# A change to a kernel

A Trainium2 kernel in raw Bass. Each change is traced through the code before it is run; then its result is given, and at the end why.

## The inputs

From the reference program:

~~~python
D_MODEL = 1024
BATCH = 1
SEQ = 256
DEPTH = 2
HEAD_DIM = 64
N_HEADS = D_MODEL // HEAD_DIM
D_FF = 4 * D_MODEL
DECAY_LORA = 64
AAA_LORA = 64
GATE_LORA = 160
N_SHIFT_MIX = 6
BLOCK_Q = 128
N_A_LAYERS = DEPTH // 2
N_B_LAYERS = DEPTH - N_A_LAYERS
NORM_EPS = 1e-6
GN_EPS = 64e-5
N_MIXERS = 2
NEG = -1e30
D_FF_2 = 4 * D_MODEL
RET_HEADS = 4
RET_DK = D_MODEL // RET_HEADS
RET_DV = 2 * RET_DK
RET_CHUNK = 128
RET_THETA = 10000.0
RET_IN = 2 * RET_HEADS * RET_DK + 2 * RET_HEADS * RET_DV
MOBA_HEADS = 8
MOBA_DH = D_MODEL // MOBA_HEADS
MOBA_BLOCK = 256
MOBA_TOPK = 3
MOBA_QCHUNK = 8
ROPE_THETA = 500000.0
ROPE_DIM = MOBA_DH // 4
MOBA_IN = 3 * MOBA_HEADS * MOBA_DH
_drawn_inputs = setup_inputs
def setup_inputs(seed=0):
    out = dict(first_inputs(seed))
    for name, value in second_inputs(seed + 1).items():
        if name != "x":
            out[name + "_2"] = value
    return out
def setup_inputs(seed=0):
    import zlib
    import numpy as np
    out = dict(_drawn_inputs(seed))
    spreads = {}
    factors = {'rwkv_w1': 8.0,
     'rwkv_w2': 8.0,
     'rwkv_a0': 2.977,
     'rwkv_a1': 3.052,
     'rwkv_a2': 3.171,
     'rwkv_k_k': 4.025,
     'rwkv_lnx_w': 2.787,
     'rwkv_lnx_b': 5.155,
     'kv_norm_g': 2.99,
     'k_norm_g': 5.84,
     'attn_norm_g': 5.918,
     'q_norm_g': 6.089,
     'ln_mlp_post_1_2': 2.787,
     'ln_mix_post_1_2': 2.904}
    for name, (base, spread) in spreads.items():
        noise = np.random.default_rng([zlib.crc32(name.encode()), seed]).standard_normal(out[name].shape)
        drawn = base * np.exp(spread * noise) if base else spread * noise
        out[name] = __import__('jax').numpy.asarray(drawn.astype(out[name].dtype))
    for name, factor in factors.items():
        out[name] = (out[name] * factor).astype(out[name].dtype)
    return out
~~~

## The kernel

This version passes the check below. Parts that the changes do not touch are left out, as marked.

~~~python
from contextlib import ExitStack
import numpy as np
import concourse.bass as bass
from concourse import mybir
F32 = mybir.dt.float32
F32R = mybir.dt.float32r
ACT = mybir.ActivationFunctionType
ALU = mybir.AluOpType
AXX = mybir.AxisListType.X
P = 128
D = 1024
T = 256
FF = 4096
MT = T // P
KT = D // P
RAW_RING, SPLIT_RING = 4, 2
UK, UN = 4, 512
# ... lines 18 to 123 left out
def build(nc, a, out):
    with ExitStack() as ctx:
        def sb(name, shape, dt=F32):
            return ctx.enter_context(nc.sbuf_tensor(name, shape, dt))
        def sem(name):
            return ctx.enter_context(nc.semaphore(name))
        X = sb("X", [P, MT, D])
        raw = sb("raw", [P, RAW_RING, UK, UN])
        whi = sb("whi", [P, SPLIT_RING, UK, UN], F32R)
        wlo = sb("wlo", [P, SPLIT_RING, UK, UN], F32R)
# ... lines 134 to 145 left out
        psum = [ctx.enter_context(nc.psum_tensor(f"bank{i}", [P, 512], F32)) for i in range(8)]
# ... lines 147 to 154 left out
        def gain(name, k):
            i = VECS.index(name)
# ... lines 157 to 159 left out
        norm_ss = small[:, 18:22].rearrange("p (m n) -> p m n", m=2)
        norm_ms, norm_rstd = small[:, 2:4], small[:, 4:6]
        norm_sd = small[:, 6:8]
        post_ss = small[:, 8:12].rearrange("p (m n) -> p m n", m=2)
        post_ms, post_sd, post_rstd = small[:, 12:14], small[:, 14:16], small[:, 16:18]
        eps_col = small[:, 22:23]
        norm_v, norm_w = small[:, 24:26], small[:, 26:28]
        bonus = small[:, 32:64]
        state_scale = small[:, 64:72]
# ... lines 169 to 174 stand in the diff
        XM = [at(6144, KT, T), at(4096, KT, T)]
        XA = at(14592, KT, T)
        w1s, a1s, g1s = at(8192, KT, LORA), at(8704, KT, LORA), at(9216, KT, GATE)
        w2s, a2s, g2a, g2b = at(10496, D), at(11520, D), at(12544, D), at(13568, D)
        QUARTER = GATE - P
        rT, kT, V, G = at(14592, KT, T), at(16640, KT, T), at(18688, MT, D), at(20736, MT, D)
        tw, ta, sga, sgb = at(22784, T), at(23040, T), at(23296, T), at(23552, T)
# ... lines 182 to 189 left out
        Y = at(0, MT, D)
# ... lines 191 to 193 left out
        M2 = [at(14592, 4, 3, P), raw[:, 2].rearrange("p k n -> p (k n)")[:, UN:4 * UN].rearrange(
            "p (h b t) -> p h b t", h=4, b=3)]
        KB = at(9264, 4, P)
        W = at(9264, D)
# ... lines 198 to 202 left out
        BONUS = raw[:, 2].rearrange("p k (a t) -> p (k a) t", a=2)
        YQS = [raw[:, 2, 0], raw[:, 2, 0]] + [at(10496, UN)] * 2
        LNROW = raw[:, 3].rearrange("p (i k) n -> p i (k n)", i=2)
        ones, mids = at(24064, P), small[:, 104:120].unsqueeze(2)
        SPREAD = at(23040, KT, P)
        fK, fKP, fV, fQ = at(0, KT, T), at(8240, NH, T), at(12336, MT, D), at(14384, KT, T)
# ... lines 209 to 213 left out
        fO, fCAUSAL = at(22192, MT, D), at(7200, 384)
        rDEC, rCOS, rSIN = at(0, RET_H, T), at(1024, T), at(1280, T)
        rQ, rK = at(1536, RET_H, 2, T), at(7168, RET_H, 2, T)
        rV, rG = at(9216, MT, 2 * D), at(13312, MT, 2 * D)
        rA, rB = [at(17408 + 512 * i, 2, T) for i in range(2)], [at(18432 + 512 * i, 2, T) for i in range(2)]
        rPT = [at(o, 384) for o in (19456, 19840, 17408, 17792)]
        RET_BANK = [4, 6, 4, 6]
        POST = at(20224, 2, D)
        PTMP = at(22272, 2, MT, UN)
        mQ, mCOS, mSIN, mSWAP, mCAUSAL = at(0, KT, T), at(2048, T), at(2304, T), at(2560, ROPE), at(2592, 384)
        mTMP, mTMP2 = at(2976, 2, T), at(3488, 2, T)
        mK, mV = at(7168, KT, T), at(9216, MT, D)
        mRB = at(4000, T)
# ... lines 227 to 232 stand in the diff
        x_in = [sem(f"x_in{i}") for i in range(4)]
        ident_in, const_in, vecs_in, lora_in = sem("ident_in"), sem("const_in"), sem("vecs_in"), sem("lora_in")
        lnrow_in, fox_in, ret_in, moba_in = sem("lnrow_in"), sem("fox_in"), sem("ret_in"), sem("moba_in")
        post_in, out_done = sem("post_in"), sem("out_done")
        ss_done, ms_done, sd_done, rstd_done, xn_ready = (sem(n) for n in (
            "ss_done", "ms_done", "sd_done", "rstd_done", "xn_ready"))
        xn_act = sem("xn_act")
        turned, turned_hi, turned_lo, hT_ready = sem("turned"), sem("turned_hi"), sem("turned_lo"), sem("hT_ready")
        residual, eps_ready = sem("residual"), sem("eps_ready")
        row_ready, half_done = sem("row_ready"), sem("half_done")
        pss_done, pms_done, psd_done, ptmp_done = (sem(n) for n in (
            "pss_done", "pms_done", "psd_done", "ptmp_done"))
        up_done, up_low, up_sum, square_done, h_hi, h_lo = (sem(n) for n in (
            "up_done", "up_low", "up_sum", "square_done", "h_hi", "h_lo"))
        dve_step, pool_step = sem("dve_step"), sem("pool_step")
        first_mixed, first_hi, first_lo, mixed, mix_hi, mix_lo, lora1, lora1_act, lora2, lora2_read = (sem(n) for n in (
            "first_mixed", "first_hi", "first_lo", "mixed", "mix_hi", "mix_lo", "lora1", "lora1_act", "lora2", "lora2_read"))
        lw_ready, centred, exps_ready, sq_ready, sums_ready, sums_ms, sums_sd, rn_ready, rn_spread, spread_read = (
            sem(n) for n in ("lw_ready", "centred", "exps_ready", "sq_ready", "sums_ready", "sums_ms", "sums_sd",
                             "rn_ready", "rn_spread", "spread_read"))
        bonus_prod, bonus_sum, bonus_read, prepared, rho_ready, scale_ready = (sem(n) for n in (
            "bonus_prod", "bonus_sum", "bonus_read", "prepared", "rho_ready", "scale_ready"))
        pair_prod, pair_masked, half_prod, half_ready, inv_prod, inv_doubled, step_prod, doubled = (sem(n) for n in (
            "pair_prod", "pair_masked", "half_prod", "half_ready", "inv_prod", "inv_doubled", "step_prod", "doubled"))
        first_masked, level_masked, bonus_copied, bonus_turned = (sem(n) for n in (
            "first_masked", "level_masked", "bonus_copied", "bonus_turned"))
        beta_prod, beta_ready, turn_prod, ti_ready, tt_ready, corner_prod, corner_ready, p1_prod, p1_ready, \
            t12_prod, t12_ready, t22_ready = (sem(n) for n in (
                "beta_prod", "beta_ready", "turn_prod", "ti_ready", "tt_ready", "corner_prod",
                "corner_ready", "p1_prod", "p1_ready", "t12_prod", "t12_ready", "t22_ready"))
        rhs_prod, rhs_ready, sa_prod, sa_ready, y_prod, y_ready, keys_turned, keys_ready, state_prod, \
            state_ready = (sem(n) for n in (
                "rhs_prod", "rhs_ready", "sa_prod", "sa_ready", "y_prod", "y_ready",
                "keys_turned", "keys_ready", "state_prod", "state_ready"))
        kappa_ready, cleared = sem("kappa_ready"), sem("cleared")
        y_centred, y_squared, gn_ms, gn_sd, y_done, gate_ready = (sem(n) for n in (
            "y_centred", "y_squared", "gn_ms", "gn_sd", "y_done", "gate_ready"))
        wf_hi, wf_lo, f_prod, f_z, f_abs, f_ln, negc_ready, zeroed, bias_in = (sem(n) for n in (
            "wf_hi", "wf_lo", "f_prod", "f_z", "f_abs", "f_ln", "negc_ready", "zeroed", "bias_in"))
        logits, masked, maxed, expd, e_turned, pt_ready, av_prod, att_out = (sem(n) for n in (
            "logits", "masked", "maxed", "expd", "e_turned", "pt_ready", "av_prod", "att_out"))
        rope_swapped, rope_cos, roped = sem("rope_swapped"), sem("rope_cos"), sem("roped")
        rotated, scores, decayed, ret_prod, ret_ss, ret_ms, ret_sd, ret_out = (sem(n) for n in (
            "rotated", "scores", "decayed", "ret_prod", "ret_ss", "ret_ms", "ret_sd", "ret_out"))
        block = ctx.enter_context(nc.Block())
        def raw_full(u):
            return 16 * (u // RAW_RING + 1)
        @block.sync
        def _(sp):
            def load_unit(name, u, row):
                if u >= RAW_RING:
                    sp.wait_ge(lo_done, u - RAW_RING + 1)
                sp.dma_start(raw[:, u % RAW_RING].rearrange("p k n -> p (k n)"), a["w_" + name][row])\
                    .then_inc(raw_landed[u % RAW_RING], 16)
            for q in range(4):
                m, f = q % 2, q // 2
                sp.dma_start(X[:, m, f * UN:(f + 1) * UN], a["x"][:, m, f * UN:(f + 1) * UN]).then_inc(x_in[q], 16)
# ... lines 290 to 298 left out
            for n, dst in (("w2", w2s), ("a2", a2s)):
                for b in range(4):
                    cols, rows = slice(2 * b * P, 2 * (b + 1) * P), slice(b % 2 * LORA, (b % 2 + 1) * LORA)
                    sp.dma_start(dst[rows, cols], a[n][:, cols]).then_inc(lora_in, 16)
            sp.dma_start(g2a[:, :], a["g2a"]).then_inc(lora_in, 16)
            for b in range(4):
                cols = slice(b % 2 * UN, (b % 2 + 1) * UN)
# ... lines 306 to 308 left out
            for name, kt, nn in GEMMS:
                if kt:
                    for i in range(nn * kt // UK):
# ... lines 312 to 321 left out
            for i in range(4):
                m, h = i // 2, i % 2
                sp.wait_ge(residual, 28 + i + 1)
                sp.dma_start(out[0, m * P:(m + 1) * P, h * UN:(h + 1) * UN], X[:, m, h * UN:(h + 1) * UN])\
                    .then_inc(out_done, 16)
            sp.wait_ge(out_done, 64)
        @block.scalar
        def _(act):
            done = [0]
            def hi_unit(u):
                act.wait_ge(raw_landed[u % RAW_RING], raw_full(u))
# ... lines 333 to 338 stand in the diff
                    done[0] += 1
            def square(name, q):
                n, m, f = NORM0[TI[name]], q % 2, q // 2
                if RESIDUALS[name]:
                    act.wait_ge(residual, RESIDUALS[name])
                else:
                    act.wait_ge(x_in[q], 16)
                if q >= 2:
                    act.wait_ge(ss_done, 4 * n + q - 1)
                act.activation(JUNK[:, m], X[:, m, f * UN:(f + 1) * UN], ACT.Square,
                               accum_out=norm_ss[:, m, f:f + 1]).then_inc(ss_done, 1)
            def root(name):
# ... lines 351 to 358 stand in the diff
                    s = slice(f * UN, (f + 1) * UN)
                    act.activation(XN[:, 1, s], X[:, 1, s], ACT.Copy, scale=norm_rstd[:, 1:2]).then_inc(xn_act, 1)
            def fetch(func, i=0):
                act.activation(small[:, i:i + 1], eps_col, func)
            def turn_hi(name, banks=None):
                i = TI[name]
                _, g, kt, _, half = TURNS[i]
                for b in banks or range(kt // 2):
# ... lines 367 to 370 left out
                    if g is None:
                        x = turn_slot(name, b)
                        act.activation(XH[:, x:x + 2], src, ACT.Copy).then_inc(turned_hi, 1)
                        continue
                    for j in range(2):
                        k = 2 * b + j
                        ins = act.activation(XH[:, half * KT + k], src[:, j], ACT.Copy, scale=gain(g, k))
                    ins.then_inc(turned_hi, 1)
            def read_chunk(name, n, put, ahead=False):
                g, kt = CHUNK0[name] + n, dict((q[0], q[1]) for q in GEMMS)[name]
                ue = U0[name] + (n + 1) * kt // UK
                hi_upto(ue + 1)
                act.wait_ge(unit_used, ue)
                if ahead:
                    hi_upto(ue + 2)
                for j in range(2):
                    put(n, j, psum[(g % 2) * 2 + j]).then_inc(acc_read["act"], 1)
            def by_feature(dst):
                return lambda n, j, b: act.activation(
                    dst[:, 4 * n + 2 * j:4 * n + 2 * j + 2], b[:, :].rearrange("p (a t) -> p a t", a=2), ACT.Copy)
            def squared_and_scaled(dst, g):
                def put(n, j, b):
                    k = 4 * n + 2 * j
                    ins = act.activation(fSQ[:, k:k + 2], b[:, :].rearrange("p (a t) -> p a t", a=2), ACT.Square)
                    if n == 1 and j == 1:
                        ins.then_inc(sq_ready, 1)
                    for e in range(2):
                        ins = act.activation(dst[:, k + e], b[:, e * T:(e + 1) * T], ACT.Copy, scale=gain(g, k + e))
                    return ins
                return put
            def by_token_plain(dst):
                return lambda n, j, b: act.activation(dst[:, j, n * UN:(n + 1) * UN], b[:, :], ACT.Copy)
            def by_token(dst, func=ACT.Copy):
                return lambda n, j, b: act.activation(dst[:, j, n * UN:(n + 1) * UN], b[:, :], func,
                                                      scale=norm_rstd[:, j:j + 1])
            def mlp(i, after):
                b, name, t0 = U0[f"mlp{i}"], f"mlp{i}", 4 * MLP_STEPS * i
                def low_half(t):
                    if t % 4 < 3:
                        act.wait_ge(up_done, (t0 + t) // 4 * 3 + t % 4 + 1)
                    else:
                        act.wait_ge(unit_used, b + (t - 3 if t > 3 else 2))
                    if t0 + t >= 4:
                        act.wait_ge(up_sum, t0 + t - 3)
                    act.activation(UPL[:, t % 4], psum[up_bank(t)][:, T:2 * T], ACT.Copy).then_inc(up_low, 1)
                def hidden_hi(t):
                    act.wait_ge(square_done, t0 + t + 1)
                    act.activation(XH[:, KT + t % 8], HID[:, t % 4], ACT.Copy).then_inc(h_hi, 1)
# ... lines 419 to 431 left out
                    hidden_hi(4 * j + 2)
                    hidden_hi(4 * j + 3)
                    if j:
                        hi_upto(ua + 6)
                hi_upto(b + MLP_UNITS)
                if after:
                    hi_upto(b + MLP_UNITS + 1)
# ... lines 439 to 459 stand in the diff
                act.wait_ge(sums_ms, i + 1)
                r = rn if i == 0 else frn
                act.activation(r, r, ACT.Sqrt).then_inc(sums_sd, 1)
            def attention(a0, heads, L, E, PT, name):
                for h in range(heads + 1):
                    if h < heads:
                        act.wait_ge(maxed, a0 + h + 1)
                        if h >= 2:
                            act.wait_ge(e_turned, a0 + h - 1)
                        for m in range(MT):
                            c0, c1 = (0, P) if m == 0 else (P, 3 * P)
                            ins = act.activation(E[:, h % 2, c0:c1], L[:, h % 2, c0:c1], ACT.Exp,
                                                 bias=att_nmax[:, h % 4, m:m + 1],
                                                 accum_out=att_sum[:, h % 16, m:m + 1])
                        ins.then_inc(expd, 1)
                    if h >= 1:
                        g = h - 1
                        act.wait_ge(e_turned, a0 + g + 1)
                        if g >= 2:
                            act.wait_ge(av_prod, a0 + g - 1)
# ... lines 480 to 485 stand in the diff
                for j in range(2):
                    k = 2 * b + j
                    ins = act.activation(hT[:, k], bank_kt(4 + b)[:, j], ACT.Copy, scale=gain("rwkv_norm_g", k))
                ins.then_inc(hT_ready, 1)
            def first_to_hi(b):
# ... lines 491 to 497 stand in the diff
            hi_upto(2)
            for b in range(1, 4):
                first_to_hi(b)
            def mix_to_hi(order, half):
                act.wait_ge(mixed, order)
                act.activation(XH[:, half * KT:(half + 1) * KT], XM[order % 2], ACT.Copy).then_inc(mix_hi, 1)
            hi_upto(3)
# ... lines 505 to 510 left out
            for q, (dst, func) in enumerate(((tw, ACT.Tanh), (ta, ACT.Copy))):
# ... lines 512 to 516 left out
            def low_rank_out(q, dst, bias):
                for b in range(4):
                    act.wait_ge(lora2, 4 * q + b + 1)
                    for j in range(2):
                        ins = act.activation(dst[:, 2 * b + j], bank_kt(4 + b)[:, j], ACT.Sigmoid,
                                             bias=gain(bias, 2 * b + j))
# ... lines 523 to 531 left out
            act.activation(lwT, sT, ACT.Copy, scale=-float(np.exp(-0.5))).then_inc(lw_ready, 1)
# ... lines 533 to 541 left out
            act.activation(E2, Lx, ACT.Exp, scale=-1.0).then_inc(exps_ready, 1)
# ... lines 543 to 563 left out
            def norm_square(r):
                act.wait_ge(y_centred, r + 1)
                act.activation(YQS[r], Y[:, r // 2, (r % 2) * UN:(r % 2 + 1) * UN], ACT.Square).then_inc(y_squared, 1)
            def norm_root(r):
                act.wait_ge(gn_ms, r + 1)
                act.activation(gn_var, gn_var, ACT.Sqrt).then_inc(gn_sd, 1)
# ... lines 570 to 572 left out
            for c in range(2):
# ... lines 574 to 592 left out
                for f in range(2):
                    act.wait_ge(doubled, 10 * c + 8 + f + 1)
                    act.activation(PM[c][HD:P, f], TT_[HD:P, f], ACT.Copy).then_inc(t22_ready, 1)
                for f in range(2):
                    act.wait_ge(t12_prod, 2 * c + f + 1)
                    act.activation(PM[c][0:HD, f], psum[6 + f][0:HD, :].rearrange("p (h s) -> p h s", h=KT),
                                   ACT.Copy, scale=-1.0).then_inc(t12_ready, 1)
                if c == 0:
                    act.wait_ge(bonus_sum, 1)
                    act.activation(rn, psum[7][:, 0:T], ACT.Copy).then_inc(bonus_copied, 1)
                for g in range(4):
                    G_ = 4 * c + g
                    act.wait_ge(rhs_prod, G_ + 1)
                    act.activation(SR[g % 2], psum[4][:, 0:256], ACT.Copy, scale=-1.0).then_inc(rhs_ready, 1)
                    if c == 0 and g == 0:
                        act.wait_ge(bonus_turned, 1)
                        for q in range(2):
                            act.activation(
                                bonus[:, q * NH:(q + 1) * NH].rearrange("p (b j f) -> p j b f", b=2, j=4),
                                psum[7][:, T + q * P:T + (q + 1) * P].rearrange("p (j w) -> p j w", j=4)[:, :, 0:4]
                                .rearrange("p j (b f) -> p j b f", b=2), ACT.Copy).then_inc(bonus_read, 1)
# ... lines 614 to 620 left out
                    act.activation(SA[g % 2], psum[4][:, 256:512], ACT.Copy).then_inc(sa_ready, 1)
                    act.wait_ge(y_prod, G_ + 1)
                    act.activation(Y[:, c, g * 256:(g + 1) * 256], psum[5][:, 0:256], ACT.Copy).then_inc(y_ready, 1)
# ... lines 624 to 649 left out
            act.activation(WFH, wf.rearrange("p k n -> p (k n)"), ACT.Copy).then_inc(wf_hi, 1)
# ... lines 651 to 658 left out
            act.activation(fl[0:NH, :], fl[0:NH, :], ACT.Exp, scale=-1.0).then_inc(f_abs, 1)
            act.wait_ge(f_abs, 2)
            act.activation(fl[0:NH, :], fl[0:NH, :], ACT.Ln, bias=1.0).then_inc(f_ln, 1)
# ... lines 662 to 685 left out
            def head_sums_of_squares(h):
                for m in range(MT):
# ... lines 688 to 690 left out
                    act.activation(JUNK[:, m], psum[RET_BANK[h] + m][:, :], ACT.Square,
                                   accum_out=ret_sums[:, 2 * h + m:2 * h + m + 1]).then_inc(ret_ss, 1)
            def head_root(h):
                act.wait_ge(ret_ms, h + 1)
                act.activation(ret_sums[:, 2 * h:2 * h + 2], ret_sums[:, 2 * h:2 * h + 2], ACT.Sqrt).then_inc(ret_sd, 1)
# ... lines 696 to 739 left out
            fetch(ACT.Exp)
# ... lines 741 to 745 left out
            fetch(ACT.Sqrt)
# ... lines 747 to 754 left out
        def _(dve):
            done = [0]
            steps = [0]
            def step(ins):
                steps[0] += 1
                ins.then_inc(dve_step, 1)
                dve.wait_ge(dve_step, steps[0])
            def lo_unit(u):
# ... lines 763 to 768 stand in the diff
                    done[0] += 1
            def stats(name):
                n = NORM0[TI[name]]
                dve.wait_ge(ss_done, 4 * (n + 1))
                step(dve.tensor_tensor(norm_ms, norm_ss[:, :, 0], norm_ss[:, :, 1], ALU.add))
                last = dve.tensor_scalar(norm_v, norm_ms, 1.0 / D, NORM_EPS, ALU.mult, ALU.add)
                if name in ROOTS:
                    last.then_inc(ms_done, 1)
                    dve.wait_ge(ms_done, ROOTS[name] + 1)
                else:
                    step(last)
                if name in ("mlp0", "mlp1"):
                    last = dve.reciprocal(norm_w, norm_v)
                elif name in ("mlp2", "mlp3"):
                    last = dve.scalar_tensor_tensor(norm_w, norm_v, NORM_EPS, norm_v, ALU.mult, ALU.mult)
                else:
                    if name == "kv":
                        dve.tensor_scalar(norm_w, norm_v, HD * NORM_EPS, None, ALU.mult)
                    dve.wait_ge(sd_done, ROOTS[name] + 1)
                    last = dve.reciprocal(norm_rstd, norm_sd)
# ... lines 789 to 794 stand in the diff
                    dve.tensor_scalar(XN[:, 0, s], X[:, 0, s], norm_rstd[:, 0:1], None, ALU.mult).then_inc(xn_ready, 1)
            def turn_lo(name, banks=None):
                i = TI[name]
                _, g, kt, _, half = TURNS[i]
                for b in banks or range(kt // 2):
                    dve.wait_ge(turned_hi, SPLIT0[i] + b + 1)
                    src = bank_kt(turn_bank(name, b))
                    k = turn_slot(name, b)
                    if g is None:
                        dve.tensor_tensor(XL[:, k:k + 2], src, XH[:, k:k + 2].bitcast(F32), ALU.subtract)\
                            .then_inc(turned_lo, 1)
                        continue
                    for j in range(2):
                        ins = dve.scalar_tensor_tensor(XL[:, k + j], src[:, j], gain(g, 2 * b + j),
                                                       XH[:, k + j].bitcast(F32), ALU.mult, ALU.subtract)
                    ins.then_inc(turned_lo, 1)
            def residual_chunks(name, after):
                for n in range(2):
                    g = CHUNK0[name] + n
                    ue = U0[name] + 3 + n
                    lo_upto(ue + 1)
                    if n:
                        turn_lo(after, (0, 1))
                    dve.wait_ge(unit_used, ue)
                    for m in range(MT):
                        x = X[:, m, n * UN:(n + 1) * UN]
                        dve.tensor_tensor(x, x, psum[(g % 2) * 2 + m][:, :], ALU.add).then_inc(residual, 1)
            def mlp(i, after):
                b, name, t0 = U0[f"mlp{i}"], f"mlp{i}", 4 * MLP_STEPS * i
                def hidden(t):
                    dve.wait_ge(up_low, t0 + t + 1)
                    dve.tensor_tensor(UPZ[:, t % 2], psum[up_bank(t)][:, 0:T], UPL[:, t % 4], ALU.add)\
# ... lines 827 to 830 left out
                def hidden_lo(t):
                    dve.wait_ge(h_hi, t0 + t + 1)
                    dve.tensor_tensor(XL[:, KT + t % 8], HID[:, t % 4], XH[:, KT + t % 8].bitcast(F32), ALU.subtract)\
                        .then_inc(h_lo, 1)
                lo_upto(b + 2)
                for j in range(MLP_STEPS):
# ... lines 837 to 843 left out
                    for f in range(UK):
# ... lines 845 to 850 left out
                if after:
                    for n in range(2):
# ... lines 853 to 855 left out
                        dve.wait_ge(unit_used, b + MLP_UNITS - 1 + n)
                        for m in range(MT):
                            x = X[:, m, n * UN:(n + 1) * UN]
                            dve.scalar_tensor_tensor(x, psum[2 + 2 * n + m][:, :], norm_w[:, m:m + 1], x,
                                                     ALU.mult, ALU.add).then_inc(residual, 1)
                    lo_upto(b + MLP_UNITS + 2)
                    turn_lo(after, (2, 3))
# ... lines 863 to 888 stand in the diff
                dve.tensor_scalar(r, psum[bank][:, 0:T], scale, eps, ALU.mult, ALU.add).then_inc(sums_ms, 1)
            def head_inverses(i):
                r = rn if i == 0 else frn
                dve.wait_ge(sums_sd, i + 1)
                if i == 0:
                    step(dve.tensor_scalar(r, r, 1e-12, None, ALU.max))
                dve.reciprocal(r, r).then_inc(rn_ready, 1)
            def head_sums(i, scale, eps):
                head_means(i, scale, eps)
                head_inverses(i)
            def att_norm(a0, g, dh, O):
# ... lines 900 to 903 left out
                step(dve.reciprocal(s, s))
# ... lines 905 to 911 left out
            def attention(a0, heads, scale, L, CAUSAL, dh, O, name):
                per = 512 // (MT * dh)
                for h in range(heads + 4):
                    if h < heads:
# ... lines 916 to 918 left out
                        dve.scalar_tensor_tensor(L[:, h % 2], psum[h % 2][:, 0:384], scale, CAUSAL,
                                                 ALU.mult, ALU.add).then_inc(masked, 1)
                        dve.wait_ge(masked, a0 + h + 1)
                        for m in range(MT):
                            c0, c1 = (0, P) if m == 0 else (P, 3 * P)
                            ins = dve.tensor_reduce(att_nmax[:, h % 4, m:m + 1], L[:, h % 2, c0:c1], AXX, ALU.max,
# ... lines 925 to 933 left out
            dve.memset(eps_col, NORM_EPS).then_inc(eps_ready, 1)
            norm_first()
            def mix_tiles(order, mu, ks):
                dst = XA if order == 3 else XM[order % 2]
                for k in ks:
                    ins = dve.scalar_tensor_tensor(dst[:, k], xxT[:, k], gain(f"mu{mu}", k), hT[:, k],
                                                   ALU.mult, ALU.add)
                return ins
            def mix(order, mu):
                mix_tiles(order, mu, range(KT)).then_inc(mixed, 1)
            def mix_to_lo(j, order, half):
                dve.wait_ge(mix_hi, j)
                s = slice(half * KT, (half + 1) * KT)
                dve.tensor_tensor(XL[:, s], XM[order % 2], XH[:, s].bitcast(F32), ALU.subtract).then_inc(mix_lo, 1)
            def first_to_lo(b):
                dve.wait_ge(first_hi, b + 1)
                s = slice(2 * b, 2 * b + 2)
                dve.tensor_tensor(XL[:, s], XM[0][:, s], XH[:, s].bitcast(F32), ALU.subtract).then_inc(first_lo, 1)
            for b in range(4):
                s = slice(2 * b, 2 * b + 2)
                dve.wait_ge(hT_ready, b + 1)
                dve.tensor_tensor(xxT[:, s, 1:T], hT[:, s, 0:T - 1], hT[:, s, 1:T], ALU.subtract)
# ... lines 956 to 962 stand in the diff
                    lo_upto(2)
                    first_to_lo(2)
            first_to_lo(3)
            mix(1, 1)
            lo_upto(3)
            dve.wait_ge(first_lo, 4)
            mix(2, 3)
# ... lines 970 to 990 left out
            step(dve.memset(ones, 1.0))
            lw16 = lwT.rearrange("p k (c t) -> p (k c) t", c=2)
            for q in range(2 * KT):
                ins = dve.tensor_tensor_scan(Lx[:, q, 1:LW], ones, lw16[:, q], 0.0, ALU.mult, ALU.add)
            step(ins)
            Lc = Lx.rearrange("p (k c) t -> p k c t", c=2)
            step(dve.tensor_copy(mids, Lx[:, :, HD:HD + 1]))
            mid2 = mids.rearrange("p (k c) o -> p k (c o)", c=2)
            step(dve.tensor_tensor(state_scale, Lc[:, :, 0, P], mid2[:, :, 0], ALU.subtract))
            step(dve.tensor_tensor(state_scale, state_scale, mid2[:, :, 1], ALU.add))
            dve.tensor_tensor(Lx, Lx, mids.broadcast_to((P, 2 * KT, LW)), ALU.subtract).then_inc(centred, 1)
# ... lines 1002 to 1020 left out
            dve.scalar_tensor_tensor(kT, sqT, 1.0, kT, ALU.add, ALU.mult).then_inc(prepared, 1)
# ... lines 1022 to 1030 left out
            def prepare(c):
# ... lines 1032 to 1034 left out
                for f in range(2):
                    dve.wait_ge(turn_prod, 2 * c + f + 1)
                    step(dve.tensor_tensor(TI_[:, f], bank8(6 + f), eight(0), ALU.mult))
                    dve.tensor_tensor(TI_[:, f], TI_[:, f], eight(1), ALU.add).then_inc(ti_ready, 1)
# ... lines 1039 to 1041 left out
            def level(c, i, work):
                for f in range(2):
# ... lines 1044 to 1046 left out
                    dve.tensor_tensor(TI_[rows, f], TI_[rows, f], bank8(6 + f)[rows], ALU.subtract).then_inc(inv_doubled, 1)
# ... lines 1048 to 1050 left out
                    else:
                        dve.wait_ge(step_prod, 2 * c + f + 1)
                        dve.tensor_tensor(TT_[:, f], TT_[:, f], bank8(f), ALU.subtract).then_inc(doubled, 1)
# ... lines 1054 to 1072 left out
            def group_norm(r, part):
# ... lines 1074 to 1082 left out
                elif part == 2:
                    dve.wait_ge(y_squared, r + 1)
                    step(dve.tensor_reduce(gn_var, YQS[r].rearrange("p (h d) -> p h d", h=8), AXX, ALU.add))
                    dve.tensor_scalar(gn_var, gn_var, 1.0 / HD, GN_EPS, ALU.mult, ALU.add).then_inc(gn_ms, 1)
# ... lines 1087 to 1097 left out
            def first_work(i):
# ... lines 1099 to 1102 left out
                if i == 4:
                    dve.wait_ge(rho_ready, 2)
                    dve.wait_ge(kappa_ready, 1)
                    dve.wait_ge(lo_done, U0["rwo"])
# ... lines 1107 to 1160 left out
            dve.tensor_tensor(WFL, wf.rearrange("p k n -> p (k n)"), WFH.bitcast(F32), ALU.subtract).then_inc(wf_lo, 1)
# ... lines 1162 to 1191 left out
            dve.tensor_scalar(fz[0:NH, :], fz[0:NH, :], fbias[0:NH, :], None, ALU.add).then_inc(f_z, 1)
# ... lines 1193 to 1220 left out
            for i, (name, dst) in enumerate((("rq", rQ), ("rk", rK))):
                for n in range(2):
                    g = CHUNK0[name] + n
                    ue = U0[name] + 2 * (n + 1)
                    lo_upto(ue + 1)
                    dve.wait_ge(unit_used, ue)
                    for j in range(2):
# ... lines 1228 to 1234 left out
                        dve.tensor_tensor(dst[:, h, 1], rB[s][:, 0], rA[s][:, 1], ALU.add).then_inc(rotated, 1)
# ... lines 1236 to 1245 left out
            def head_mean(h):
                dve.wait_ge(ret_ss, 2 * h + 2)
                q = ret_sums[:, 2 * h:2 * h + 2]
                dve.tensor_scalar(q, q, 1.0 / RET_DV, NORM_EPS, ALU.mult, ALU.add).then_inc(ret_ms, 1)
# ... lines 1250 to 1296 left out
            def read_scaled(name, dst, n):
                g, ue = CHUNK0[name] + n, U0[name] + 2 * (n + 1)
                lo_upto(ue + 1)
                dve.wait_ge(unit_used, ue)
# ... lines 1301 to 1304 left out
            def rope(i, name, src, b):
# ... lines 1306 to 1313 left out
                dve.tensor_tensor(x, mTMP[0:ROPE], mTMP2[0:ROPE], ALU.add).then_inc(roped, 1)
# ... lines 1315 to 1333 left out
        def _(pool):
# ... lines 1335 to 1350 left out
            def gate(r):
# ... lines 1352 to 1363 left out
                pool.tensor_tensor(w, w, LNROW[:, 1, cols], ALU.add).then_inc(pool_step, 1)
# ... lines 1365 to 1373 left out
            pool.wait_ge(lo_done, U0["rwo"])
# ... lines 1375 to 1411 left out
        def _(pe):
# ... lines 1413 to 1455 left out
            def chunk(name, n, form, half=0, kts=KT, ready=None, by_rows=False, mids=()):
# ... lines 1457 to 1460 left out
                for kg in range(kts // UK):
# ... lines 1462 to 1465 left out
                    pe.wait_ge(lo_done, u + 1)
# ... lines 1467 to 1489 left out
                    if by_rows and kg == kts // UK - 1:
                        for m in range(MT):
# ... lines 1492 to 1496 left out
                            if m == 0:
                                ins.then_inc(half_done, 1)
                    ins.then_inc(unit_used, 1)
# ... lines 1500 to 1505 left out
            def mlp(i, after):
                b, name, t0 = U0[f"mlp{i}"], f"mlp{i}", 4 * MLP_STEPS * i
                def up(u, j, kg):
                    pe.wait_ge(lo_done, u + 1)
# ... lines 1510 to 1529 left out
                    ins.then_inc(unit_used, 1)
                def down(u, n, j):
                    pe.wait_ge(lo_done, u + 1)
# ... lines 1533 to 1536 left out
                    for q in range(UK * MT):
# ... lines 1538 to 1543 left out
                        if by_rows and q == UK - 1:
                            ins.then_inc(half_done, 1)
                    ins.then_inc(unit_used, 1)
# ... lines 1547 to 1716 left out
            def r_tiles():
                g = CHUNK0["r"] + 1
                pe.wait_ge(acc_read["act"], READ_COUNT[g - 2][1])
                for kt in range(KT):
                    u, k = U0["r"] + 2 + kt // UK, kt % UK
                    pe.wait_ge(lo_done, u + 1)
# ... lines 1723 to 1727 left out
                    if k == UK - 1:
                        ins.then_inc(unit_used, 1)
# ... lines 1730 to 1883 left out
            def both_columns(name, ready, ahead, after=None):
                for kg in range(2):
                    for n in range(2):
# ... lines 1887 to 1889 left out
                        pe.wait_ge(lo_done, u + 1)
                        by_rows = after is None and kg == 1 and n == 1
                        for q in range(UK * MT):
# ... lines 1893 to 1903 left out
                            if by_rows and q == UK - 1:
                                ins.then_inc(half_done, 1)
                        ins.then_inc(unit_used, 1)
# ... lines 1907 to 2078 left out
~~~

## The check

Each version is built for the chip and then run in the instruction-level simulator with its race detector on. The run must end, and the outputs must be finite and agree with the reference within bounds. A version can fail by a data race, a semaphore race, a deadlock, NaN or inf, wrong values, a read of memory that it has not written, or a refusal by the build. The simulator fills memory that was never written with NaN and refuses most reads of bytes that still belong to an earlier tile. The race detector takes semaphore waits and drains, with what follows from them, as order. Queue order serves between TensorE's matmuls and transposes, except in the row-tile case below; on another engine it does not order a compute instruction's write after an earlier compute instruction's read, whatever the distance. It also counts as data races, when nothing orders them, two engines on one PSUM bank and 32-partition quadrant, reads included; two matmuls from different row tiles of one tiling mode into one bank and quadrant; and two Pool instructions in which different Q7 cores both read or both write the same 16 partitions, the cores being counted from each operand's start partition. A wait on an engine's compute instruction covers its earlier compute instructions. Most reads of SBUF or PSUM bytes last written under another tensor's name are refused, padding included.

## Change 1, to the kernel above

~~~diff
--- before.py
+++ after.py
@@ -169,6 +169,8 @@
         gn_mean, gn_var = small[:, 72:80], small[:, 88:96]
         XN, JUNK = at(4096, MT, D), at(6144, 2, UN)
         UPL, UPZ, HID = at(8240, 4, T), at(9264, 2, T), at(9776, 4, T)
+        def squares_order(i):
+            return ((0, 0), (0, 1), (1, 0), (1, 1)) if i in (0, 3) else ((0, 0), (1, 0), (0, 1), (1, 1))
         def up_bank(t):
             return (0, 1, 2, 3)[t] if t < 4 else (0, 1, 6, 7)[t % 4]
         hT, xxT = at(0, KT, T), at(2048, KT, T)
@@ -227,6 +229,7 @@
         mL, mE, mPT = at(11264, 2, 384), at(12032, 2, 384), at(12800, 2, 384)
         mO = at(13568, MT, D)
         raw_landed = [sem(f"raw_landed{i}") for i in range(RAW_RING)]
+        hi_half = sem("hi_half")
         hi_done, lo_done, unit_used = sem("hi_done"), sem("lo_done"), sem("unit_used")
         acc_read = {"act": sem("acc_read_act"), "dve": sem("acc_read_dve")}
         spread_in = sem("spread_in")
@@ -333,6 +336,15 @@
                 if u >= SPLIT_RING:
                     act.wait_ge(unit_used, u - SPLIT_RING + 1)
                 act.activation(whi[:, u % SPLIT_RING], raw[:, u % RAW_RING], ACT.Copy).then_inc(hi_done, 1)
+            def hi_halves(u):
+                act.wait_ge(raw_landed[u % RAW_RING], raw_full(u))
+                if u >= SPLIT_RING:
+                    act.wait_ge(unit_used, u - SPLIT_RING + 1)
+                for e in range(2):
+                    s = slice(e * UK // 2, (e + 1) * UK // 2)
+                    act.activation(whi[:, u % SPLIT_RING, s], raw[:, u % RAW_RING, s], ACT.Copy)\
+                        .then_inc(hi_done if e else hi_half, 1)
+                done[0] += 1
             def hi_upto(n):
                 while done[0] < min(n, UNITS):
                     hi_unit(done[0])
@@ -351,8 +363,11 @@
                 act.wait_ge(ms_done, ROOTS[name] + 1)
                 act.activation(norm_sd, norm_v, ACT.Sqrt).then_inc(sd_done, 1)
             def norm_first():
-                for q in range(4):
+                for q in (0, 1):
                     square("rwkv", q)
+                act.wait_ge(x_in[3], 16)
+                act.activation(XM[0][:, 4:6].rearrange("p k t -> p (k t)"), X[:, 1, UN:D], ACT.Square,
+                               accum_out=norm_ss[:, 1, 1:2]).then_inc(ss_done, 1)
                 root("rwkv")
                 act.wait_ge(rstd_done, 1)
                 for f in range(2):
@@ -439,21 +454,24 @@
                     turn_hi(after, (0, 1))
                     hi_upto(b + MLP_UNITS + 2)
             def post_norm(i, u_of, bank0):
-                for n in range(2):
-                    hi_upto(u_of(n) + 1)
-                    for m in range(MT):
-                        if n == 0 or m:
-                            act.wait_ge(unit_used, u_of(n))
-                        else:
-                            act.wait_ge(half_done, i + 1)
-                        if n:
-                            act.wait_ge(pss_done, 4 * i + m + 1)
-                        act.activation(JUNK[:, m], psum[bank0 + 2 * n + m][:, :], ACT.Square,
-                                       accum_out=post_ss[:, m, n:n + 1]).then_inc(pss_done, 1)
-                        if n:
-                            act.wait_ge(pms_done, 2 * i + m + 1)
-                            act.activation(post_sd[:, m:m + 1], post_ms[:, m:m + 1], ACT.Sqrt, scale=1.0 / D,
-                                           bias=norm_w[:, m:m + 1] if i % 2 else eps_col).then_inc(psd_done, 1)
+                order = squares_order(i)
+                hi_upto(u_of(0) + 1)
+                for q, (n, m) in enumerate(order):
+                    if (q == 2 if i == 0 else q == 0) and i < 3:
+                        hi_upto(u_of(1))
+                        hi_halves(u_of(1))
+                    if m == 0 and n:
+                        act.wait_ge(half_done, i + 1)
+                    else:
+                        act.wait_ge(unit_used, u_of(n))
+                    if n:
+                        act.wait_ge(pss_done, 4 * i + order.index((0, m)) + 1)
+                    act.activation(JUNK[:, m], psum[bank0 + 2 * n + m][:, :], ACT.Square,
+                                   accum_out=post_ss[:, m, n:n + 1]).then_inc(pss_done, 1)
+                    if n:
+                        act.wait_ge(pms_done, 2 * i + m + 1)
+                        act.activation(post_sd[:, m:m + 1], post_ms[:, m:m + 1], ACT.Sqrt, scale=1.0 / D,
+                                       bias=norm_w[:, m:m + 1] if i % 2 else eps_col).then_inc(psd_done, 1)
             def head_squares(i, src):
                 act.activation(KKSQ if i == 0 else fSQ, src, ACT.Square).then_inc(sq_ready, 1)
             def head_roots(i):
@@ -480,6 +498,7 @@
                         act.activation(PT[:, g % 2], psum[2 + g % 2][:, 0:384], ACT.Copy).then_inc(pt_ready, 1)
             act.wait_ge(vecs_in, 16)
             act.wait_ge(eps_ready, 1)
+            fetch(ACT.Sqrt)
             norm_first()
             def first_turned(b):
                 act.wait_ge(turned, b + 1)
@@ -491,7 +510,7 @@
                 act.wait_ge(first_mixed, b + 1)
                 act.activation(XH[:, 2 * b:2 * b + 2], XM[0][:, 2 * b:2 * b + 2], ACT.Copy).then_inc(first_hi, 1)
             first_turned(0)
-            hi_upto(1)
+            hi_halves(0)
             first_to_hi(0)
             for b in range(1, 4):
                 first_turned(b)
@@ -763,6 +782,14 @@
                 dve.wait_ge(hi_done, u + 1)
                 dve.tensor_tensor(wlo[:, u % SPLIT_RING], raw[:, u % RAW_RING],
                                   whi[:, u % SPLIT_RING].bitcast(F32), ALU.subtract).then_inc(lo_done, 1)
+            def lo_halves(i, u):
+                for e in range(2):
+                    s = slice(e * UK // 2, (e + 1) * UK // 2)
+                    dve.wait_ge(hi_done if e else hi_half, u + 1 if e else i)
+                    ins = dve.tensor_tensor(wlo[:, u % SPLIT_RING, s], raw[:, u % RAW_RING, s],
+                                            whi[:, u % SPLIT_RING, s].bitcast(F32), ALU.subtract)
+                ins.then_inc(lo_done, 1)
+                done[0] += 1
             def lo_upto(n):
                 while done[0] < min(n, UNITS):
                     lo_unit(done[0])
@@ -789,6 +816,9 @@
                 last.then_inc(rstd_done, 1)
                 dve.wait_ge(rstd_done, n + 1)
             def norm_first():
+                dve.wait_ge(x_in[2], 16)
+                step(dve.tensor_tensor(XN[:, 0, UN:D], X[:, 0, UN:D], X[:, 0, UN:D], ALU.mult))
+                dve.tensor_reduce(norm_ss[:, 0, 1:2], XN[:, 0, UN:D], AXX, ALU.add).then_inc(ss_done, 1)
                 stats("rwkv")
                 for f in range(2):
                     s = slice(f * UN, (f + 1) * UN)
@@ -863,26 +893,36 @@
             def post_norm(i, ue, bank0, row):
                 if i % 2 == 0:
                     dve.wait_ge(post_in, 16 * (i + 2))
+                order = squares_order(i)
                 def gained(n, m):
-                    dve.wait_ge(pss_done, 4 * i + 2 * n + m + 1)
+                    if n == 0:
+                        dve.wait_ge(unit_used, ue - (4 if i == 0 else 1))
+                    elif m == 0:
+                        dve.wait_ge(half_done, i + 1)
+                    else:
+                        dve.wait_ge(unit_used, ue)
                     dve.tensor_tensor(PTMP[:, n, m], psum[bank0 + 2 * n + m][:, :], POST[:, row, n * UN:(n + 1) * UN],
                                       ALU.mult).then_inc(ptmp_done, 1)
                 lo_upto(ue)
                 gained(0, 0)
-                gained(0, 1)
-                lo_upto(ue + 1)
+                if i in (0, 3):
+                    gained(0, 1)
+                if i < 3:
+                    lo_halves(i + 2, ue)
                 for m in range(MT):
-                    dve.wait_ge(pss_done, 4 * i + 3 + m)
+                    gained(1, m)
+                    dve.wait_ge(pss_done, 4 * i + order.index((1, m)) + 1)
                     dve.tensor_tensor(post_ms[:, m:m + 1], post_ss[:, m, 0:1], post_ss[:, m, 1:2], ALU.add)\
                         .then_inc(pms_done, 1)
-                    gained(1, m)
                     dve.wait_ge(psd_done, 2 * i + m + 1)
                     step(dve.reciprocal(post_rstd[:, m:m + 1], post_sd[:, m:m + 1]))
-                    dve.wait_ge(ptmp_done, 4 * i + 3 + m)
+                    dve.wait_ge(ptmp_done, 4 * i + (3 + m if i in (0, 3) else 2 + 2 * m))
                     for n in range(2):
                         x = X[:, m, n * UN:(n + 1) * UN]
                         dve.scalar_tensor_tensor(x, PTMP[:, n, m], post_rstd[:, m:m + 1], x, ALU.mult, ALU.add)\
                             .then_inc(residual, 1)
+                    if m == 0 and i in (1, 2):
+                        gained(0, 1)
             def head_means(i, scale, eps):
                 r, bank = (rn, 2) if i == 0 else (frn, 4)
                 dve.wait_ge(sums_ready, i + 1)
@@ -956,7 +996,7 @@
                 step(dve.tensor_scalar(xxT[:, s, 0:1], hT[:, s, 0:1], -1.0, None, ALU.mult))
                 mix_tiles(0, 2, range(2 * b, 2 * b + 2)).then_inc(first_mixed, 1)
                 if b == 0:
-                    lo_upto(1)
+                    lo_halves(1, 0)
                     first_to_lo(0)
                 if b == 2:
                     first_to_lo(1)
~~~

### Trace

1. The diff, hunk by hunk.
 - `squares_order(i)`: a host tuple of (n, m), n outer for i in (0, 3), m outer for i in (1, 2).
 - New semaphore `hi_half`.
 - `hi_halves(u)` on ScalarE: `whi`, `raw`, `hi_half`, `hi_done`.
 - ScalarE `norm_first`: squares q = 0 and 1, then q = 3 into `XM[0][:, 4:6]`; `x_in[3]`, `norm_ss`, `ss_done`.
 - ScalarE `post_norm`: new order and waits; `JUNK`, `post_ss`, banks `bank0+2n+m`, `pss_done`, `pms_done`, `psd_done`, `half_done`, `unit_used`.
 - `fetch(ACT.Sqrt)` at the start: `small[:, 0:1]`.
 - `hi_halves(0)` replaces `hi_upto(1)`.
 - `lo_halves(i, u)` on VectorE: `wlo`, `hi_half`, `hi_done`, `lo_done`.
 - VectorE `norm_first`: square of q = 2 into `XN[:, 0, UN:D]`, a reduce into `norm_ss[:, 0, 1:2]`, `ss_done`.
 - VectorE `post_norm`: `gained` waits on `unit_used`/`half_done` in place of `pss_done`; `ptmp_done` counts.
 - `lo_halves(1, 0)` replaces `lo_upto(1)`.

2. `hi_halves`, u = 0. `s` is 0:2 and then 2:4. The first half increments `hi_half` to 1, the second increments `hi_done` to 1. `lo_halves(1, 0)` waits `hi_half` 1, then `hi_done` 1; its second subtract increments `lo_done`. Can TensorE, waiting `lo_done` 1, miss the first half of `wlo`? A wait on a compute instruction covers that engine's earlier compute instructions, so no. Could `wlo` be overwritten while still read? The `hi_half` increment follows ScalarE's `unit_used` wait, so the slot is free. Closed.

3. `hi_half` later: `lo_halves(i + 2, ue)` waits 2, 3, 4 for i = 0, 1, 2, against one increment per `hi_halves` call after the first. The counts agree. For the unit index, ScalarE runs `hi_upto(u_of(1))` and then `hi_halves(u_of(1))`. That is sound if `done` has not passed `u_of(1)`. The printed mlp lines use `unit_used` targets `b + MLP_UNITS - 1 + n` and stop at `hi_upto(b + MLP_UNITS)` without `after`; for targets of that form `done` equals `u_of(1)`. The callers are left out.

4. First norm. Does `ss_done` reach 4 without every square? Increments are ScalarE q0, q1, q3 and VectorE q2, four in all, so `dve.wait_ge(ss_done, 4)` needs all of them. Later squares that wait on `ss_done` wait 4n+1 or more, above this norm's total of 4. The columns of `norm_ss` are (0,0), (1,0), (1,1) from ScalarE and (0,1) from VectorE, disjoint.

5. Scratch for q3: `XM[0]` starts at 6144 with tiles of 256, so 4:6 is 7168 to 7680. `JUNK` is 6144 to 7168 and `XN` 4096 to 6144, so there is no overlap. VectorE's later mix into `XM[0][:, 4:6]` waits `hT_ready`, which ScalarE raises after that Square. On VectorE the product in `XN[:, 0, UN:D]` goes through `step`, the reduce reads it, and the later `tensor_scalar` write follows `ss_done` 4, which includes the reduce. Closed.

6. `fetch(ACT.Sqrt)` comes after `act.wait_ge(eps_ready, 1)`, so `eps_col` is written before it is read. Its output column 0 lies outside the named norm columns. An SBUF `[P, 1]` operand is legal here.

7. `post_norm` semaphores. For i = 1 the order is (0,0), (1,0), (0,1), (1,1). ScalarE at (1,0) waits `pss_done` 4+1 and raises it to 6; VectorE's m = 0 waits 4+1+1 = 6, adds, and raises `pms_done` to 3; ScalarE waits 2·1+0+1 = 3. For m = 1, (1,1) waits 7 and VectorE waits 8. For i = 0 VectorE waits 3 and 4. `ptmp_done`: i = 1 issues (0,0), (1,0) before the wait of 4+2, then (0,1), (1,1) before 4+4; i = 0 waits 3 and 4. No cycle appears.

8. PSUM in `post_norm`. The removed line `dve.wait_ge(pss_done, 4 * i + 2 * n + m + 1)` held VectorE's read of `psum[bank0 + 2 * n + m]` until ScalarE's Square of the same bank had finished. The new waits name only TensorE's progress. Does anything else order the two readers?

9. i = 0, n = 0. VectorE first runs `lo_upto(ue)`, which needs `hi_done` = ue. ScalarE does only `hi_upto(u_of(0) + 1)` before squares (0,0) and (0,1), and makes the remaining units at q == 2. With `ue - 4` as the n = 0 target, units up to ue-1 come after both squares, provided the omitted caller has not run further ahead. So `gained(0, 0)` and `gained(0, 1)` follow the squares through `hi_done`. That pair closes.

10. i = 0, n = 1, m = 0. ScalarE at q = 2 runs `hi_halves(u_of(1))`, then `act.wait_ge(half_done, i + 1)`, then `act.wait_ge(pss_done, 1)`, then Square reads `psum[bank0 + 2]`. VectorE runs `lo_halves(2, ue)`, whose `hi_done` wait is met before that Square, then `gained(1, 0)` waits `half_done` 1 and reads `psum[bank0 + 2]`. VectorE's `pss_done` wait stands after `gained(1, m)`, and ScalarE waits `pms_done` only after its Square. Neither read precedes the other by any semaphore.

11. i = 1, n = 0, m = 0 is alike. ScalarE runs `hi_halves` first and then reads `bank0` after `unit_used`; VectorE runs `lo_upto(ue)`, already satisfied by units made before the squares, and `gained(0, 0)` reads `bank0` after the same `unit_used`. `gained(1, 1)` against Square (1,1) on `bank0 + 3` is open in the same way: the `pss_done` wait comes after it.

12. Both readers cover all 128 partitions, hence all four quadrants of the bank. The Trainium skill's PSUM page states that two different engines on one bank and quadrant collide, ScalarE read with VectorE read included, with an error raised and wrong data for the readers. The check counts reads too. The suspicion stands.

13. Weighing: the startup changes and the half splits close on the printed lines, and the counts balance, so no hang or semaphore race is met earlier. The unordered pair of PSUM reads in `post_norm` needs no rare schedule: `gained(1, m)` has no order with the Square of the same bank in any of the four calls. The forecast is a PSUM bank conflict between ScalarE and VectorE, first on `bank0 + 2` in the call with i = 0.

Verdict before the run: it fails with a data race (chance of passing: 4 in 100).

### Result

The version failed with a data race.

~~~text
PsumBankConflict: PSUM bank conflict (core 0): Activation READ(bank2) and the earlier DVE READ(bank2) both use PSUM bank 2, partitions 0-31, and nothing orders them: the earlier instruction is DVE instruction #852 and engine Activation is only synchronized with DVE instructions through #847.
Prior Instruction I-4146 : DVE TensorTensor wait:S[half_done]>=1 out=[dt.float32@arena_set+23296:[[24320, 128], [1, 512]]] in=[dt.float32@bank2_set:[[512, 128], [1, 512]], dt.float32@arena_set+20736:[[24320, 128], [1, 512]]] op=AluOpType.mult  update:S[ptmp_done]++1
Current Instruction I-1840 : ACT Activation wait:S[pss_done]>=1 out=[dt.float32@arena_set+6144:[[24320, 128], [1, 512]], dt.float32@small_set+9:[[128, 128], [1, 1]]] in=[dt.float32@bank2_set:[[512, 128], [1, 512]], 0, 1, 0] func=ActivationFunctionType.Square  update:S[pss_done]++1
~~~

## Trying a fix

Steps 8 to 10 found this fault. DVE #852, waiting `half_done` 1, is `gained(1, 0)` in call 0; the Activation waiting `pss_done` 1 is Square (1,0), both on bank 2. Every `gained` needs its own Square's `pss_done` count, taken from `order`; that also mends steps 11's calls.

~~~diff
--- before.py
+++ after.py
@@ -896,10 +896,5 @@
                 order = squares_order(i)
                 def gained(n, m):
-                    if n == 0:
-                        dve.wait_ge(unit_used, ue - (4 if i == 0 else 1))
-                    elif m == 0:
-                        dve.wait_ge(half_done, i + 1)
-                    else:
-                        dve.wait_ge(unit_used, ue)
+                    dve.wait_ge(pss_done, 4 * i + order.index((n, m)) + 1)
                     dve.tensor_tensor(PTMP[:, n, m], psum[bank0 + 2 * n + m][:, :], POST[:, row, n * UN:(n + 1) * UN],
                                       ALU.mult).then_inc(ptmp_done, 1)
~~~

Each `gained` now follows the Square of its own bank, and through it the TensorE writes. ScalarE waits `pms_done` only after Square (1,m), so the earlier wait in `gained(1, m)` closes no cycle; for i = 1 and 2 the `gained(0, 1)` wait is met after `pms_done` for m = 0. The remaining risk is a left-out TensorE wait that counts `ptmp_done` or `residual` in the old order. It weighs little against the match with the original handshake. Chance of passing: 83 in 100.

The patched version passed the check.

The run confirms that the `pss_done` wait in `gained` ends the conflict, and the check reports no other fault; the patched version was not run on a chip. It cures the fault. It gives up the multiply's overlap with the Square of its own bank, and the pre-change place of the `post_ms` add, ahead of `gained(1, m)`, stays lost. "Every `gained` needs" is too wide: by step 9, n = 0 of i = 0 follows through `hi_done`.

## Why change 1 failed

Two engines may not use one PSUM bank and quadrant without order, reads against reads included: the check's statement and the Trainium skill's PSUM page both say so. Before the change each multiply waited for the Square of its own bank, so the two reads never met. A wait of both readers on TensorE orders each with the writer only. A chip is exposed too: that page reports an error and wrong data for colliding ScalarE and VectorE reads.

The trace in hindsight. Step 10 decided it, since both reads start from `half_done` 1 and the later waits come too late to help. The message puts the pair on bank 2, so `bank0` is 0 in that call.

Step 2 names a `unit_used` wait that `hi_halves(0)` does not make, since 0 is below `SPLIT_RING`; its conclusion holds because no earlier unit used that slot.

Steps 3, 9 and 11 lean on left-out callers, for `done` against `u_of(1)` and for `ue` against `u_of(0)`. The further open pairs of step 11 are not named by the message, and no run tests them alone. The patched version orders them through `pss_done`. It keeps the startup changes and the half splits of steps 2 to 6 and passes with them, though no run tests those hunks alone.

To carry over. When a wait on another reader's semaphore is swapped for a wait on the producer, check whether two engines may now read one PSUM bank and quadrant at once, because reads against reads count as a collision.
